# A change to a kernel

A Trainium2 kernel in Tile. Each change is traced through the code before it is run; then its result is given, and at the end why.

## The inputs

From the reference program:

~~~python
D_MODEL = 1024
BATCH = 1
SEQ = 1024
DEPTH = 2
DEC_BATCH = 1
DEC_SEQ = 32
PAST_LEN = 512
CHUNK = 64
Q_BLOCK = 128
N_MIXERS = 2
N_SSD = (DEPTH + 1) // 2
N_SB = DEPTH // 2
SSD_EXPAND = 2
D_INNER = SSD_EXPAND * D_MODEL
SSD_HEADDIM = 64
SSD_HEADS = D_INNER // SSD_HEADDIM
SSD_GROUPS = 8
SSD_HPG = SSD_HEADS // SSD_GROUPS
SSD_STATE = 128
SSD_CONV = 4
CONV_DIM = D_INNER + 2 * SSD_GROUPS * SSD_STATE
D_IN_PROJ = 2 * D_INNER + 2 * SSD_GROUPS * SSD_STATE + SSD_HEADS
SB_HEADS = 16
SB_HEADDIM = D_MODEL // SB_HEADS
SB_SCALE = 1.0 / math.sqrt(SB_HEADDIM)
D_FF = 4 * D_MODEL
EPS = 1e-6
kernel_name = 'hybrid_ssd_stickbreaking_stream_step'
_first_inputs = setup_inputs
_narrow_inputs = setup_inputs
~~~

The reference program's inputs, by name, type and shape:

~~~text
x_prompt: float32 [1, 1024, 1024]
x_sample: float32 [1, 32, 1024]
state_ssm: float32 [1, 1, 32, 64, 128]
state_conv: float32 [1, 1, 3, 4096]
cache_k: float32 [1, 1, 512, 16, 64]
cache_v: float32 [1, 1, 512, 16, 64]
norm_mix: float32 [2, 1024]
norm_mlp: float32 [2, 1024]
ssd_in_w: float32 [1, 1024, 6176]
ssd_conv_w: float32 [1, 4, 4096]
ssd_conv_b: float32 [1, 4096]
ssd_dt_bias: float32 [1, 32]
ssd_a_log: float32 [1, 32]
ssd_d: float32 [1, 32]
ssd_norm_w: float32 [1, 2048]
ssd_out_w: float32 [1, 2048, 1024]
sb_qkv_w: float32 [1, 1024, 3072]
sb_q_gain: float32 [1, 64]
sb_k_gain: float32 [1, 64]
sb_out_w: float32 [1, 1024, 1024]
mlp_up: float32 [2, 1024, 4096]
mlp_down: float32 [2, 4096, 1024]
~~~

## The kernel

This version passes the check below. Parts that the changes do not touch are left out, as marked.

~~~python
from contextlib import ExitStack
import concourse.bass as bass
import concourse.tile as tile
from concourse import mybir
from concourse._compat import with_exitstack
F32 = mybir.dt.float32
F32R = mybir.dt.float32r
BF16 = mybir.dt.bfloat16
AF = mybir.ActivationFunctionType
ALU = mybir.AluOpType
PSUM = bass.MemoryType.PSUM
D = 1024
SEQ = 1024
DEC = 32
T = SEQ + DEC
KD = D // 128
NG = 3
GW = T // NG
GRP = [slice(g * GW, (g + 1) * GW) for g in range(NG)]
EPS = 1e-6
PAST = 512
C_ONES = 0
C_BLK = 128
C_ID = 256
C_MASK = 384
C_NMIX = 512
C_NMLP = C_NMIX + 16
C_CW = C_NMLP + 16
C_CB = C_CW + 128
C_SC = C_CB + 32
C_DTB = C_SC + 96
C_AL = C_DTB + 1
C_DS = C_AL + 1
C_NW = C_DS + 16
C_QG = C_NW + 16
# ... lines 36 to 47 stand in the diff
    while j < m:
        side[j]()
        j += 1
def late(make, n):
    box = []
    def go(i):
        if i == 0:
            box.extend(make())
            assert len(box) == n, len(box)
        box[i]()
    return [lambda i=i: go(i) for i in range(n)]
@with_exitstack
def hybrid_step(ctx: ExitStack, tc: tile.TileContext, xt, cst, cbf, w_in, w_out, w_up0, w_dn0, w_qkv, w_o,
                w_up1, w_dn1, ssm0, ck, cv, y_o, pssm_o, sssm_o, conv_o, pk_o, v_o):
    nc = tc.nc
    ve, sc, gp, te = nc.vector, nc.scalar, nc.gpsimd, nc.tensor
    dma = nc.sync.dma_start
    cp = ctx.enter_context(tc.tile_pool(name="cp", bufs=1))
    ap = ctx.enter_context(tc.tile_pool(name="ap", bufs=1))
    wp = ctx.enter_context(tc.tile_pool(name="wp", bufs=2))
    hx = ctx.enter_context(tc.tile_pool(name="hx", bufs=1))
    dp = ctx.enter_context(tc.tile_pool(name="dp", bufs=1, space=bass.MemoryType.DRAM))
    cs = cp.tile([128, NC_COLS], F32, name="cs", tag="cs")
    cb16 = cp.tile([128, 320], BF16, name="cb16", tag="cb16")
    ident = cs[:, C_ID:C_ID + 128]
    ones = cs[:, C_ONES:C_ONES + 128]
    blk = cs[:, C_BLK:C_BLK + 128]
    def col(c, n=1):
        return cs[:, c:c + n]
    rstd = ap.tile([128, T], F32, name="rstd", tag="rstd")
    xg = {}
    def load_w(src, name, split=True):
        if isinstance(src, bass.AP):
            st = wp.tile([128, 1024], F32, name=f"ws_{name}", tag="ws", bufs=2)
            dma(st, src)
            if not split:
                return st
        else:
            st = src
        hi = wp.tile([128, 1024], F32R, name=f"wh_{name}", tag="wh", bufs=3)
        lo = wp.tile([128, 1024], F32R, name=f"wl_{name}", tag="wl", bufs=3)
# ... lines 89 to 95 stand in the diff
            box["w"] = w() if callable(w) else load_w(src, name)
            box["ps"] = [pp.tile([128, 512], F32, name=f"ps_{name}_{g}", tag=tag) for g in range(NG)]
        def kstep(k):
            if k == 0:
                start()
            wh, wl = box["w"]
            xh, xl = xs[k]
            c = k * (1024 // nk) + f0
            for i, (a, b) in enumerate(((wh, xh), (wh, xl), (wl, xh))):
                for g in range(NG):
                    te.matmul(box["ps"][g][:, :GW], a[:, c:c + 128], b[:, GRP[g]],
                              start=(k == 0 and i == 0), stop=(k == nk - 1 and i == 2))
            if k == nk - 1:
                if mid:
                    mid()
                for g in range(NG):
                    evac(g, box["ps"][g][:, :GW])
        def gstep(g, k0):
            if k0 == 0:
                if g == 0:
# ... lines 116 to 131 stand in the diff
            f()
    def xsplit(d, x, gain, name):
        h = ap.tile([128, T], F32R, name=f"xh_{name}", tag=f"xh{d}")
        l = ap.tile([128, T], F32R, name=f"xl_{name}", tag=f"xl{d}")
        if gain is None:
            sc.activation(h, x, AF.Copy)
            ve.tensor_tensor(l, x, h.bitcast(F32), op=ALU.subtract)
        else:
            sc.activation(h, x, AF.Copy, scale=gain)
            ve.scalar_tensor_tensor(l, x, gain, h.bitcast(F32), op0=ALU.mult, op1=ALU.subtract)
        xg[d] = (h, l)
# ... lines 143 to 148 stand in the diff
        ve.scalar_tensor_tensor(q, m, -0.5, q, op0=ALU.mult, op1=ALU.mult)
        ve.scalar_tensor_tensor(out, q, 1.5, out, op0=ALU.add, op1=ALU.mult)
    def colsum(pp, tag, lhs, x, name):
        out = []
        for g in range(NG):
            ps = pp.tile([128, 512], F32, name=f"ss_{name}{g}", tag=tag)
            te.matmul(ps[:, :GW], lhs, x[:, GRP[g]], start=True, stop=True)
            out.append(ps)
        return out
    class Norm:
        def __init__(self, gain_col, tp, name, tag="sq", bufs=2):
            self.tp, self.name, self.gain, self.tag, self.bufs = tp, name, gain_col, tag, bufs
            self.n = 0
        def scratch(self, name):
            return self.tp.tile([128, T], F32, name=f"{name}_{self.name}", tag=self.tag, bufs=self.bufs)
        def add(self, d, x, sq=None, add=None):
            xsplit(d, x, col(self.gain + d), f"{self.name}{d}")
            s = self.scratch(f"sq{d}") if self.n else rstd
            if sq is gp:
                gp.tensor_tensor(s, x, x, op=ALU.mult)
            else:
                sc.activation(s, x, AF.Square)
            if self.n:
                (add or (ve if self.n == KD - 1 else gp)).tensor_tensor(rstd, rstd, s, op=ALU.add)
            self.n += 1
        def finish(self, pp, tag="g"):
            newton(colsum(pp, tag, ones, rstd, self.name), D, rstd, self.scratch("m"), self.scratch("q"))
    def ssd_layer():
# ... lines 177 to 179 left out
        st = ExitStack()
        with st:
            sp = st.enter_context(tc.tile_pool(name="sp", bufs=1))
            qp = st.enter_context(tc.tile_pool(name="qp", bufs=2))
            first = ExitStack()
            pg = first.enter_context(tc.tile_pool(name="p0", bufs=8, space=PSUM))
# ... lines 186 to 190 left out
            nm = Norm(C_NMIX, qp, "n0", tag="cv")
            for d in range(KD):
                x = hx.tile([128, T], F32, name=f"x0_{d}", tag=f"h{d}")
                dma(x, xt[d])
                if d == 0:
                    dma(cs, cst)
                nm.add(d, x, gp if d % 2 else sc, ve)
            dma(cb16, cbf)
# ... lines 199 to 205 left out
            v, dt, u, s, s2, q, acs, rs = (P32(n) for n in ("dtv", "dt", "dtu", "dts", "dts2", "dtq", "acs", "rs"))
            ve.memset(v[:, 256:SW], 0.0)
            def dt_evac(g, ps):
                t0, t1 = g * GW, (g + 1) * GW
                for sg in range(5):
                    lo, hi = max(256 * sg, t0), min(256 * sg + 256, t1, T)
                    if lo < hi:
                        p0, c0 = (32 * sg, lo - 256 * sg) if sg < 4 else (0, lo - 768)
                        ve.tensor_tensor(v[p0:p0 + 32, c0:c0 + hi - lo], ps[96:128, lo - t0:hi - t0],
                                         rstd[96:128, lo:hi], op=ALU.mult)
            def dt_chain():
                na = qp.tile([128, 1], F32, name="na", tag="na", bufs=1)
                sc.activation(na, col(C_AL), AF.Exp)
                sc.activation(v, v, AF.Identity, bias=col(C_DTB))
                sc.activation(u, v, AF.Abs)
                sc.activation(u, u, AF.Exp, scale=-1.0)
# ... lines 222 to 266 left out
            def conv_tile(g, kind):
# ... lines 268 to 272 left out
                def evac(gi, ps):
# ... lines 274 to 286 left out
                    a = qp.tile([128, T + 6], F32, name=f"cv_{g}{kind}", tag="cv", bufs=2)
# ... lines 288 to 298 left out
            def z_tile(g, j):
                fi = 6 * g + 4 + j
                box = {}
                def slot():
                    if g == 7:
                        return hx.tile([128, T], F32, name=f"z_{g}{j}", tag=f"h{j}")
                    return qp.tile([128, T], F32, name=f"z_{g}{j}", tag=f"z{j}", bufs=1)
                def evac(gi, ps):
# ... lines 307 to 311 left out
                        t = qp.tile([128, T + 6], F32, name=f"zt_{g}{j}", tag="cv", bufs=2)
# ... lines 313 to 316 left out
            def scan_thunks(g):
                out = []
                box = {}
                def stage_a(c):
                    w = 128 if c < 8 else 32
                    tk = slice(128 * c, 128 * c + w)
                    B, C, x0, x1 = (slots[g, k] for k in ("B", "C", "x0", "x1"))
                    ab = qp.tile([128, 4, 128], F32, name=f"ab_{g}_{c}", tag="ab", bufs=3)
                    dma(ab[:, :, :w], acs_d[4 * g:4 * g + 4, tk].partition_broadcast(128))
                    A = pa.tile([128, 512], F32, name=f"pa_{g}_{c}", tag="pa", bufs=2)
                    te.matmul(A[0:w, 0:w], B[:, tk], C[:, tk], start=True, stop=True)
                    te.transpose(A[0:w, 128:256], x0[:, tk], ident)
                    te.transpose(A[0:w, 256:384], x1[:, tk], ident)
                    te.transpose(A[0:w, 384:512], B[:, tk], ident)
                    cbm = qp.tile([128, 128], F32, name=f"cbm_{g}_{c}", tag="cbm")
                    ve.tensor_tensor(cbm[0:w, :w], A[0:w, 0:w], cs[0:w, C_MASK:C_MASK + w], op=ALU.mult)
                    L = qp.tile([128, 4, 128], F32, name=f"L_{g}_{c}", tag="L")
                    for h in range(4):
                        ve.tensor_scalar(L[0:w, h, :w], ab[0:w, h, :w], naT[0:w, c, 4 * g + h:4 * g + h + 1], 0.0,
                                         op0=ALU.add, op1=ALU.min)
                    sc.activation(L[0:w, :, :w], L[0:w, :, :w], AF.Exp)
                    ve.tensor_tensor(L[0:w, :, :w], L[0:w, :, :w], cbm[0:w, None, :w].to_broadcast([w, 4, w]), op=ALU.mult)
                    xd = qp.tile([128, 2, 256], F32, name=f"xd_{g}_{c}", tag="xd")
                    xv = A[0:w, 128:384].rearrange("p (h d) -> p h d", d=64)
                    for i, src in enumerate((dtT, ddT)):
                        ve.tensor_tensor(xd[0:w, i, :].rearrange("p (h d) -> p h d", d=64), xv,
                                         src[0:w, c, 4 * g:4 * g + 4, None].to_broadcast([w, 4, 64]), op=ALU.mult)
                    bt = qp.tile([128, 128], F32, name=f"bt_{g}_{c}", tag="bt")
                    sc.activation(bt[0:w, :], A[0:w, 384:512], AF.Copy)
                    if c > 0:
                        sc.activation(ab[:, :, :w], ab[:, :, :w], AF.Exp)
                        gp.tensor_tensor(ab[:, :, :w], ab[:, :, :w],
                                         C[:, None, tk].to_broadcast([128, 4, w]), op=ALU.mult)
                    box[c] = (L, xd, bt, ab)
                def stage_b(c):
                    w = 128 if c < 8 else 32
                    tk = slice(128 * c, 128 * c + w)
                    L, xd, bt, ce = box.pop(c)
                    if c == 8:
                        h = qp.tile([128, 256], F32, name=f"h0_{g}", tag="hst", bufs=3)
                        dma(h, ssm0[g])
                    elif c == 0:
                        h = None
                    else:
                        h = box["h"]
                    Bp = pa.tile([128, 512], F32, name=f"pb_{g}_{c}", tag="pb", bufs=2)
                    te.matmul(Bp[:, 256:512], bt[0:w, :], xd[0:w, 1, :], start=True, stop=True)
                    for hd in range(4):
                        o = Bp[64 * (hd % 2):64 * (hd % 2) + 64, 128 * (hd // 2):128 * (hd // 2) + w]
                        te.matmul(o, xd[0:w, 0, 64 * hd:64 * hd + 64], L[0:w, hd, :w], start=True, stop=(h is None))
                        if h is not None:
                            te.matmul(o, h[:, 64 * hd:64 * hd + 64], ce[:, hd, :w], start=False, stop=True)
                    hn = qp.tile([128, 256], F32, name=f"h_{g}_{c}", tag="hst", bufs=3)
                    if h is None:
                        ve.tensor_copy(hn, Bp[:, 256:512])
                    else:
                        ht = qp.tile([128, 256], F32, name=f"ht_{g}_{c}", tag="ht", bufs=1)
                        gp.tensor_tensor(ht.rearrange("p (h d) -> p h d", d=64), h.rearrange("p (h d) -> p h d", d=64),
                                         een[:, 4 * g:4 * g + 4, c, None].to_broadcast([128, 4, 64]), op=ALU.mult)
                        ve.tensor_tensor(hn, ht, Bp[:, 256:512], op=ALU.add)
                    for j in range(2):
                        x = slots[g, f"x{j}"]
                        ve.scalar_tensor_tensor(x[:, tk], x[:, tk], col(C_DS + 2 * g + j), Bp[:, 128 * j:128 * j + w],
                                                op0=ALU.mult, op1=ALU.add)
                    box["h"] = hn
                    if c == 7:
                        dma(pssm_o[g], hn)
                    if c == 8:
                        dma(sssm_o[g], hn)
                for c in range(9):
                    out.append(lambda c=c: stage_a(c))
                    if c > 0:
                        out.append(lambda c=c: stage_b(c - 1))
                out.append(lambda: stage_b(8))
                return out
            def gate(g):
                ys = [slots[g, f"x{j}"] for j in range(2)]
                box = {}
                def scratch(n):
                    return qp.tile([128, T + 6], F32, name=f"{n}_{g}", tag="cv", bufs=2)[:, :T]
                def a():
                    box["s"] = [scratch(f"gs{j}") for j in range(2)]
                    for j in range(2):
                        gp.tensor_tensor(ys[j], ys[j], slots[g, f"z{j}"], op=ALU.mult)
                        sc.activation(box["s"][j], ys[j], AF.Square)
                    gp.tensor_tensor(box["s"][0], box["s"][0], box["s"][1], op=ALU.add)
                def b():
                    m = qp.tile([128, T], F32, name=f"gm_{g}", tag="gm", bufs=1)
                    newton(colsum(pa, "pb", ones, box["s"][0], f"g{g}"), 256, box["s"][1], m, box["s"][0])
                def c():
                    for j in range(2):
                        ve.scalar_tensor_tensor(ys[j], ys[j], col(C_NW + 2 * g + j), box["s"][1],
                                                op0=ALU.mult, op1=ALU.mult)
                        dma(yn_d[2 * g + j], ys[j])
                return [a, b, c]
            run(gemm(None, [xg[k] for k in range(KD)], pg, dt_evac, "dt", w=lambda: w48, mid=lambda: nm.finish(pg)))
            run(conv_tile(0, "B"))
            run(conv_tile(0, "C"))
            dt_chain()
            run(conv_tile(0, "x0"))
            run(conv_tile(0, "x1"))
            dt_tokens()
            first.close()
            pg = st.enter_context(tc.tile_pool(name="pg", bufs=4, space=PSUM, reuse_waits="tile"))
            pa = st.enter_context(tc.tile_pool(name="pa", bufs=2, space=PSUM, reuse_waits="tile"))
            for g in range(8):
                main, side = [], scan_thunks(g)
                gt = gate(g - 1) if g > 0 else []
                if g > 0:
                    main += z_tile(g - 1, 0) + z_tile(g - 1, 1)
                if g < 7:
                    for k in ("B", "C", "x0", "x1"):
                        main += gt[0:1] + conv_tile(g + 1, k)
# ... lines 430 to 436 stand in the diff
            X = load_x(xt, (2, 3, 4, 5, 0, 1, 6, 7))
            main = []
            for b in range(2):
                main += late(lambda b=b: down_block(w_out[b], load_o(yn_d, b, sp, lambda i: f"pre{i % 2}", 1), X, pg,
# ... lines 441 to 455 stand in the diff
            if j == 0:
                box["w"] = load_w(src[dpair], f"{name}_{dpair}")
            return box["w"]
        for dpair in range(4):
# ... lines 460 to 466 stand in the diff
    def mlp(X, w_up, w_dn, mp, pp, name, done):
        mids = {}
        def up(f):
            def evac(g, ps):
                if g == 0:
                    mids[f] = (mp.tile([128, T], F32R, name=f"mh_{name}{f}", tag="mh", bufs=6),
                               mp.tile([128, T], F32R, name=f"ml_{name}{f}", tag="ml", bufs=6))
                h, l = mids[f]
                v = mp.tile([128, GW], F32, name=f"v_{name}{f}{g}", tag="v", bufs=3)
                ve.scalar_tensor_tensor(v, ps, 0.0, rstd[:, GRP[g]], op0=ALU.max, op1=ALU.mult)
                sc.activation(h[:, GRP[g]], v, AF.Square)
                gp.tensor_tensor(v, v, v, op=ALU.mult)
                ve.tensor_tensor(l[:, GRP[g]], v, h[:, GRP[g]].bitcast(F32), op=ALU.subtract)
            run(gemm(w_up[f], [xg[k] for k in range(KD)], pp, evac, f"u{name}{f}"))
        for f in range(6):
            up(f)
        for b in range(8):
            run(down_block(w_dn[b], [mids[4 * b + i] for i in range(4)], X, pp, f"d{name}{b}",
# ... lines 485 to 559 stand in the diff
                r = slice(64 * h, 64 * h + 64)
# ... lines 561 to 567 stand in the diff
                        te.matmul(z[:, :nn], a[r, qb], b[r, kc], start=(t == 0), stop=(t == 2 and pc < nz - 1))
# ... lines 569 to 645 stand in the diff
        for d in range(KD):
            dma(X[d], src[d])
        return X
    def load_o(src, b, tp, tag, bufs=2, mids=False):
        xs = []
        for i in range(4):
            y = tp.tile([128, T], F32, name=f"yl_{tp.name}{b}{i}", tag=tag(i) if callable(tag) else tag, bufs=bufs)
            dma(y, src[4 * b + i])
            if mids:
                xs.append((tp.tile([128, T], F32R, name=f"yh_{tp.name}{b}{i}", tag="mh", bufs=6),
                           tp.tile([128, T], F32R, name=f"yo_{tp.name}{b}{i}", tag="ml", bufs=6)))
                sc.activation(xs[i][0], y, AF.Copy)
                ve.tensor_tensor(xs[i][1], y, xs[i][0].bitcast(F32), op=ALU.subtract)
            else:
                xsplit(4 * (b % 2) + i, y, None, f"y{b}{i}")
                xs.append(xg[4 * (b % 2) + i])
        return xs
# ... lines 663 to 670 stand in the diff
            run(down_block(w_out[b], load_o(yn_d, b, mp, "sq", mids=b == 3), X, pp, f"o{b}",
                           (lambda d: nm.add(d, X[d])) if b == 3 else None))
        nm.finish(pp)
        def done(d):
            dma(x_d[d], X[d])
            nm2.add(d, X[d])
# ... lines 677 to 685 stand in the diff
        mlp(X, w_up1, w_dn1, mp, pp, "b", lambda d: dma(y_o[d], X[d]))
def _layout(i):
    import ml_dtypes
    import numpy as np
    def tiles(w, kt, fw):
        k, f = w.shape
        a = w.reshape(k // (128 * kt), kt, 128, f // fw, fw).transpose(0, 3, 2, 1, 4)
        return np.ascontiguousarray(a.reshape(k // (128 * kt), f // fw, 128, kt * fw))
    def cols(v):
        return v.reshape(-1, 128).T
    a = {}
    x = np.concatenate([i["x_prompt"][0], i["x_sample"][0]], axis=0)
    a["xt"] = np.ascontiguousarray(x.T).reshape(KD, 128, T)
# ... lines 699 to 706 left out
    c[:, C_CW:C_CW + 128] = i["ssd_conv_w"][0].reshape(4, 32, 128).transpose(2, 1, 0).reshape(128, 128)
    c[:, C_CB:C_CB + 32] = cols(i["ssd_conv_b"])
    c[:, C_SC:C_SC + 96] = i["state_conv"][0, 0].reshape(3, 32, 128).transpose(2, 1, 0).reshape(128, 96)
# ... lines 710 to 713 left out
    c[:, C_QG] = np.tile(i["sb_q_gain"][0], 2)
    c[:, C_KG] = np.tile(i["sb_k_gain"][0], 2)
    a["cst"] = c
    b = np.zeros((128, 320), np.float32)
    b[:, 0:128] = np.eye(128)
    b[:, 128:256] = np.where(r[None] >= r[:, None], -1e30, 0.0)
    b[:64, 256:288] = np.where(r[None, :32] >= r[:64, None] % 32, -1e30, 0.0)
    a["cbf"] = b.astype(ml_dtypes.bfloat16)
    w = i["ssd_in_w"][0]
    f = []
    for g in range(8):
        for s in (4096 + 128 * g, 5120 + 128 * g, 2048 + 256 * g, 2176 + 256 * g, 256 * g, 256 * g + 128):
            f.append(w[:, s:s + 128])
# ... lines 727 to 733 stand in the diff
        a[f"w_up{l}"] = tiles(i["mlp_up"][l], 8, 128)[0]
        a[f"w_dn{l}"] = tiles(i["mlp_down"][l], 4, 256)
    a["ssm0"] = np.ascontiguousarray(i["state_ssm"][0, 0].reshape(8, 256, 128).transpose(0, 2, 1))
    a["ck"] = np.ascontiguousarray(i["cache_k"][0, 0].reshape(PAST, D).T).reshape(8, 128, PAST)
    a["cv"] = np.ascontiguousarray(i["cache_v"][0, 0].reshape(4, 128, 8, 128).transpose(2, 1, 0, 3))
    return a
_INS = ["xt", "cst", "cbf", "w_in", "w_out", "w_up0", "w_dn0", "w_qkv", "w_o", "w_up1", "w_dn1", "ssm0", "ck", "cv"]
_OUTS = {"y": (KD, 128, T), "pssm": (8, 128, 256), "sssm": (8, 128, 256), "conv": (128, 32, 6),
         "pk": (8, 128, T), "v": (8, 128, T)}
def kernel(**inputs):
# ... lines 744 to 749 left out
    for n in _INS:
        arrays[f"in_{n}"] = lay[n]
        args.append(nc.dram_tensor(f"in_{n}", lay[n].shape, mybir.dt.from_np(lay[n].dtype), kind="ExternalInput").ap())
    for n, s in _OUTS.items():
        args.append(nc.dram_tensor(f"out_{n}", s, F32, kind="ExternalOutput").ap())
# ... lines 755 to 758 left out
def _unlay(o):
    import numpy as np
    c = np.ascontiguousarray
    def tokens(a):
        return a.reshape(D, T).T
    y, k, v = tokens(o["y"]), tokens(o["pk"]), tokens(o["v"])
    conv = o["conv"].transpose(2, 1, 0).reshape(6, 4096)
    ps, ss = (c(o[n].transpose(0, 2, 1)).reshape(1, 1, 32, 64, 128) for n in ("pssm", "sssm"))
    heads = (1, 1, -1, 16, 64)
    return (c(y[None, :SEQ]), c(y[None, SEQ:]), ps, c(conv[None, None, 0:3]),
            c(k[:SEQ]).reshape(heads), c(v[:SEQ]).reshape(heads), ss, c(conv[None, None, 3:6]),
            c(k[SEQ:]).reshape(heads), c(v[SEQ:]).reshape(heads))
~~~

## The check

Each version is built for the chip and then run in the instruction-level simulator with its race detector on. The run must end, and the outputs must be finite and agree with the reference within bounds. A version can fail by a data race, a semaphore race, a deadlock, NaN or inf, wrong values, a read of memory that it has not written, or a refusal by the build. The simulator fills memory that was never written with NaN and refuses most reads of bytes that still belong to an earlier tile. Tile gives a tile its slot at its first write; tiles of one tag take their slots in the order in which the code first writes them, while other ready work may be reordered; a deadlock over slots is found when the kernel is built. The race detector takes semaphore waits and drains, with what follows from them, as order. Queue order serves between TensorE's matmuls and transposes, except in the row-tile case below; on another engine it does not order a compute instruction's write after an earlier compute instruction's read, whatever the distance. It also counts as data races, when nothing orders them, two engines on one PSUM bank and 32-partition quadrant, reads included; two matmuls from different row tiles of one tiling mode into one bank and quadrant; and two Pool instructions in which different Q7 cores both read or both write the same 16 partitions, the cores being counted from each operand's start partition. A wait on an engine's compute instruction covers its earlier compute instructions. Most reads of SBUF or PSUM bytes last written under another tensor's name are refused, padding included.

## Change 1, to the kernel above

~~~diff
--- before.py
+++ after.py
@@ -36,12 +36,12 @@
 C_KG = C_QG + 1
 C_HALF = C_KG + 1
 NC_COLS = C_HALF + 4
-def weave(main, side):
+def weave(main, side, lead=0):
     n, m = len(main), len(side)
     j = 0
     for i, f in enumerate(main):
         f()
-        want = (i + 1) * m // n
+        want = max(i + 1 - lead, 0) * m // (n - lead)
         while j < want:
             side[j]()
             j += 1
@@ -89,7 +89,7 @@
         sc.activation(hi, st, AF.Copy)
         ve.tensor_tensor(lo, st, hi.bitcast(F32), op=ALU.subtract)
         return hi, lo
-    def gemm(src, xs, pp, evac, name, f0=0, w=None, tag="g", gmajor=False, mid=None):
+    def gemm(src, xs, pp, evac, name, f0=0, w=None, tag="g", gmajor=False, mid=None, step=4):
         box = {}
         nk = len(xs)
         def start():
@@ -116,16 +116,16 @@
                     box["w"] = w() if callable(w) else load_w(src, name)
                 box["ps"] = pp.tile([128, 512], F32, name=f"ps_{name}_{g}", tag=tag)
             wh, wl = box["w"]
-            for k in range(k0, min(k0 + 4, nk)):
+            for k in range(k0, min(k0 + step, nk)):
                 xh, xl = xs[k]
                 c = k * (1024 // nk) + f0
                 for i, (a, b) in enumerate(((wh, xh), (wh, xl), (wl, xh))):
                     te.matmul(box["ps"][:, :GW], a[:, c:c + 128], b[:, GRP[g]],
                               start=(k == 0 and i == 0), stop=(k == nk - 1 and i == 2))
-            if k0 + 4 >= nk:
+            if k0 + step >= nk:
                 evac(g, box["ps"][:, :GW])
         if gmajor:
-            return [lambda g=g, k=k: gstep(g, k) for g in range(NG) for k in range(0, nk, 4)]
+            return [lambda g=g, k=k: gstep(g, k) for g in range(NG) for k in range(0, nk, step)]
         return [lambda k=k: kstep(k) for k in range(nk)]
     def run(thunks):
         for f in thunks:
@@ -143,6 +143,8 @@
     def newton(pss, n, out, m, q):
         for g, ps in enumerate(pss):
             ve.tensor_scalar(m[:, GRP[g]], ps[:, :GW], 1.0 / n, EPS, op0=ALU.mult, op1=ALU.add)
+        rsqrt(m, out, q)
+    def rsqrt(m, out, q):
         sc.activation(out, m, AF.Ln)
         sc.activation(out, out, AF.Exp, scale=-0.5)
         sc.activation(q, out, AF.Square)
@@ -430,7 +432,7 @@
                         gt = gt[1:]
                 else:
                     main += gt[0:1] + z_tile(7, 0) + gt[1:2] + z_tile(7, 1) + gt[2:3]
-                weave(main, side)
+                weave(main, side, 4)
             dma(conv_o, cvo)
             gt = gate(7)
             gt[0]()
@@ -441,15 +443,15 @@
                                                     f"o{b}", gmajor=True), 24)
             run(main[:5] + gt[1:2] + main[5:10] + gt[2:] + main[10:])
         return yn_d, X
-    def mlp_pools(st, name):
+    def mlp_pools(st, stp, name):
         mp = st.enter_context(tc.tile_pool(name=f"mp{name}", bufs=2, reuse_waits="tile"))
-        pp = st.enter_context(tc.tile_pool(name=f"pp{name}", bufs=8, space=PSUM, reuse_waits="tile"))
+        pp = stp.enter_context(tc.tile_pool(name=f"pp{name}", bufs=8, space=PSUM, reuse_waits="tile"))
         return mp, pp
     def accum(X, d):
         def f(g, ps):
             ve.tensor_tensor(X[d][:, GRP[g]], X[d][:, GRP[g]], ps, op=ALU.add)
         return f
-    def down_block(src, xs, X, pp, name, done=None, gmajor=False):
+    def down_block(src, xs, X, pp, name, done=None, gmajor=False, step=4):
         out = []
         box = {}
         def weights(dpair, j):
@@ -460,7 +462,7 @@
             for j in range(2):
                 d = 2 * dpair + j
                 out += gemm(None, xs, pp, accum(X, d), f"{name}_{d}", f0=128 * j,
-                            w=lambda dpair=dpair, j=j: weights(dpair, j), gmajor=gmajor)
+                            w=lambda dpair=dpair, j=j: weights(dpair, j), gmajor=gmajor, step=step)
                 if done:
                     out.append(lambda d=d: done(d))
         return out
@@ -485,75 +487,94 @@
                            done if b == 7 else None))
             for f in range(4 * b + 6, min(4 * b + 10, 32)):
                 up(f)
-    def attention(o_d, x_d, aa):
+    def attention(o_d, x_d, aa, pp, close_pp):
         at = aa.enter_context(tc.tile_pool(name="at", bufs=2, reuse_waits="tile"))
-        pg = aa.enter_context(tc.tile_pool(name="atg", bufs=2, space=PSUM, reuse_waits="tile"))
-        pz = aa.enter_context(tc.tile_pool(name="atz", bufs=3, space=PSUM, reuse_waits="tile"))
-        pw = aa.enter_context(tc.tile_pool(name="atw", bufs=2, space=PSUM, reuse_waits="tile"))
-        po = aa.enter_context(tc.tile_pool(name="ato", bufs=1, space=PSUM, reuse_waits="tile"))
+        pools = {}
         xs = [xg[k] for k in range(KD)]
         data = {}
-        def project(hp, j):
+        extras = []
+        done = [0]
+        def project(hp, j, first=False):
             box = {}
-            nm = f"{'qkv'[j]}{hp}"
+            nm = f"{'kqv'[j]}{hp}"
+            pt, tag = (pp, "g") if first else (pools["w"], "w")
             def evac(g, ps):
                 if g == 0:
                     box["r"] = at.tile([128, T], F32, name=f"raw_{nm}", tag="raw", bufs=3)
                 ve.tensor_tensor(box["r"][:, GRP[g]], ps, rstd[:, GRP[g]], op=ALU.mult)
                 if g == NG - 1:
-                    (finish_v if j == 2 else finish_qk)()
-            def finish_v():
+                    parts = vparts() if j == 2 else qkparts()
+                    if first:
+                        run(parts)
+                    else:
+                        parts[0]()
+                        extras.extend((done[0] + (3 if j == 2 else 6), f) for f in parts[1:])
+            def vparts():
                 r = box["r"]
-                dma(v_o[hp], r)
                 V = at.tile([128, 9, 128], F32, name=f"V_{hp}", tag="V", bufs=2)
-                for c0, n in ((0, 4), (4, 4), (8, 1)):
-                    ps = pw.tile([128, 4, 128], F32, name=f"vt_{hp}{c0}", tag="w")
+                data[hp, "V"] = V
+                def tr(c0, n):
+                    ps = pt.tile([128, 4, 128], F32, name=f"vt_{hp}{c0}", tag=tag)
                     w = 32 if c0 == 8 else 128
                     for c in range(c0, c0 + n):
                         te.transpose(ps[0:w, c - c0, :], r[:, 128 * c:128 * c + w], ident)
                     sc.activation(V[0:w, c0:c0 + n, :], ps[0:w, :n, :], AF.Copy)
-                data[hp, "V"] = V
-            def finish_qk():
+                    if c0 == 8:
+                        data[hp, "ready"] = True
+                return [lambda: dma(v_o[hp], r), lambda: tr(0, 4), lambda: tr(4, 4), lambda: tr(8, 1)]
+            def qkparts():
                 r = box["r"]
-                sq = at.tile([128, T], F32, name=f"sq_{nm}", tag="p", bufs=2)
+                sq = at.tile([128, T], F32, name=f"sq_{nm}", tag="sq", bufs=1)
                 m = at.tile([128, T], F32, name=f"hm_{nm}", tag="hm", bufs=1)
                 rs = at.tile([128, T], F32, name=f"rs_{nm}", tag="rs", bufs=1)
-                sc.activation(sq, r, AF.Square)
-                newton(colsum(pw, "w", blk, sq, nm), 64, rs, m, sq)
-                ve.scalar_tensor_tensor(r, r, col(C_QG if j == 0 else C_KG), rs, op0=ALU.mult, op1=ALU.mult)
-                h = hx.tile([128, SEQ], F32R, name=f"h_{nm}", tag=f"h{4 * (hp % 2) + 2 * j}")
-                l = hx.tile([128, SEQ], F32R, name=f"l_{nm}", tag=f"h{4 * (hp % 2) + 2 * j + 1}")
-                sc.activation(h, r[:, :SEQ], AF.Copy)
-                ve.tensor_tensor(l, r[:, :SEQ], h.bitcast(F32), op=ALU.subtract)
-                data[hp, j] = (h, l)
-                if j == 1:
-                    dma(pk_o[hp], r)
-                    ks = at.tile([128, DEC], F32, name=f"ks_{hp}", tag="ks", bufs=2)
-                    ve.tensor_copy(ks, r[:, SEQ:])
-                    data[hp, "ks"] = ks
-                else:
-                    qs = at.tile([128, 2 * DEC], F32, name=f"qs_{hp}", tag="qs", bufs=2)
-                    gp.memset(qs, 0.0)
-                    ve.tensor_copy(qs[0:64, 0:DEC], r[0:64, SEQ:])
-                    ve.tensor_copy(qs[64:128, DEC:], r[64:128, SEQ:])
-                    data[hp, "qs"] = qs
-            return gemm(w_qkv[3 * hp + j], xs, pg, evac, nm, gmajor=True)
-        def attend(hp):
-            box = {}
-            def stick(z, W, np_, nm):
-                p = at.tile([128, T], F32, name=f"p_{nm}", tag="p", bufs=2)
-                b = at.tile([128, T], F32, name=f"b_{nm}", tag="b", bufs=2)
-                c = 0
-                for ps, w in z:
-                    sc.activation(p[0:np_, c:c + w], ps[0:np_, :w], AF.Sigmoid, scale=-0.125)
-                    sc.activation(b[0:np_, c:c + w], ps[0:np_, :w], AF.Sigmoid, scale=0.125)
-                    c += w
-                ve.tensor_tensor_scan(p[0:np_, 1:W][:, ::-1], p[0:np_, 1:W][:, ::-1], p[0:np_, 1:W][:, ::-1], 1.0,
-                                      op0=ALU.mult, op1=ALU.bypass)
-                gp.tensor_tensor(b[0:np_, 0:W - 1], b[0:np_, 0:W - 1], p[0:np_, 1:W], op=ALU.mult)
-                return b
-            def stage_a(i, h):
-                (qh, ql), (kh, kl) = data[hp, 0], data[hp, 1]
+                def stat(g):
+                    ps = pt.tile([128, 512], F32, name=f"ss_{nm}{g}", tag=tag)
+                    te.matmul(ps[:, :GW], blk, sq[:, GRP[g]], start=True, stop=True)
+                    ve.tensor_scalar(m[:, GRP[g]], ps[:, :GW], 1.0 / 64, EPS, op0=ALU.mult, op1=ALU.add)
+                    if g == NG - 1:
+                        rest()
+                def rest():
+                    rsqrt(m, rs, sq)
+                    ve.scalar_tensor_tensor(r, r, col(C_KG if j == 0 else C_QG), rs, op0=ALU.mult, op1=ALU.mult)
+                    h = hx.tile([128, SEQ], F32R, name=f"h_{nm}", tag=f"h{4 * (hp % 2) + 2 * j}")
+                    l = hx.tile([128, SEQ], F32R, name=f"l_{nm}", tag=f"h{4 * (hp % 2) + 2 * j + 1}")
+                    sc.activation(h, r[:, :SEQ], AF.Copy)
+                    ve.tensor_tensor(l, r[:, :SEQ], h.bitcast(F32), op=ALU.subtract)
+                    data[hp, j] = (h, l)
+                    if j == 0:
+                        dma(pk_o[hp], r)
+                        ks = at.tile([128, DEC], F32, name=f"ks_{hp}", tag="ks", bufs=2)
+                        ve.tensor_copy(ks, r[:, SEQ:])
+                        data[hp, "ks"] = ks
+                    else:
+                        qs = at.tile([128, 2 * DEC], F32, name=f"qs_{hp}", tag="qs", bufs=2)
+                        gp.memset(qs, 0.0)
+                        ve.tensor_copy(qs[0:64, 0:DEC], r[0:64, SEQ:])
+                        ve.tensor_copy(qs[64:128, DEC:], r[64:128, SEQ:])
+                        data[hp, "qs"] = qs
+                return [lambda: sc.activation(sq, r, AF.Square)] + [lambda g=g: stat(g) for g in range(NG)]
+            return gemm(w_qkv[3 * hp + j], xs, pp if first else pools["g"], evac, nm, gmajor=not first, step=1)
+        def stick(z, W, np_, nm):
+            p = at.tile([128, SEQ], F32, name=f"p_{nm}", tag="p", bufs=2)
+            b = at.tile([128, SEQ], F32, name=f"b_{nm}", tag="b", bufs=3)
+            c = 0
+            for ps, w in z:
+                sc.activation(p[0:np_, c:c + w], ps[0:np_, :w], AF.Sigmoid, scale=-0.125)
+                sc.activation(b[0:np_, c:c + w], ps[0:np_, :w], AF.Sigmoid, scale=0.125)
+                c += w
+            ve.tensor_tensor_scan(p[0:np_, 1:W][:, ::-1], p[0:np_, 1:W][:, ::-1], p[0:np_, 1:W][:, ::-1], 1.0,
+                                  op0=ALU.mult, op1=ALU.bypass)
+            gp.tensor_tensor(b[0:np_, 0:W - 1], b[0:np_, 0:W - 1], p[0:np_, 1:W], op=ALU.mult)
+            return b
+        class Unit:
+            def __init__(self, hp, i, h):
+                self.hp, self.i, self.h = hp, i, h
+                self.cost = 0.375 * (i + 1) + 0.1
+                self.pieces = [(c0, min(4, i + 1 - c0)) for c0 in range(0, i + 1, 4)]
+                self.ps, self.wt = {}, {}
+            def scores(self):
+                hp, i, h = self.hp, self.i, self.h
+                (kh, kl), (qh, ql) = data[hp, 0], data[hp, 1]
                 W = 128 * (i + 1)
                 nz = 1 if W <= 512 else 2
                 n = W // nz
@@ -561,7 +582,7 @@
                 qb = slice(128 * i, 128 * i + 128)
                 zs = []
                 for pc in range(nz):
-                    z = pz.tile([128, 512], F32, name=f"z_{hp}{i}{h}{pc}", tag="z")
+                    z = pools["z"].tile([128, 512], F32, name=f"z_{hp}{i}{h}{pc}", tag="z")
                     nn = max(n, 256)
                     kc = slice(pc * n, pc * n + nn)
                     for t, (a, b) in enumerate(((qh, kh), (qh, kl), (ql, kh))):
@@ -569,77 +590,125 @@
                     if pc == nz - 1:
                         te.matmul(z[:, n - 128:n], cb16[:, 0:128], cb16[:, 128:256], start=False, stop=True)
                     zs.append((z, n))
-                box[i, h] = stick(zs, W, 128, f"{hp}{i}{h}")
-            def stage_b(i, h):
-                b = box.pop((i, h))
+                self.b = stick(zs, W, 128, f"{hp}{i}{h}")
+            def transposes(self, c0, n):
+                nm = f"{self.hp}{self.i}{self.h}{c0}"
+                ps = pools["w"].tile([128, 4, 128], F32, name=f"wt_{nm}", tag="w")
+                for c in range(n):
+                    te.transpose(ps[:, c, :], self.b[:, 128 * (c0 + c):128 * (c0 + c) + 128], ident)
+                wt = at.tile([128, 4, 128], F32, name=f"wts_{nm}", tag="wt", bufs=3)
+                if c0 == 0:
+                    sc.activation(wt[:, :n, :], ps[:, :n, :], AF.Copy)
+                else:
+                    ve.tensor_copy(wt[:, :n, :], ps[:, :n, :])
+                self.wt[c0] = wt
+            def products(self, c0, n):
+                hp, i, h = self.hp, self.i, self.h
                 V = data[hp, "V"]
-                if h == 0:
-                    box["o"] = po.tile([128, 512], F32, name=f"o_{hp}{i}", tag="o")
-                o = box["o"]
-                for c0 in range(0, i + 1, 4):
-                    n = min(4, i + 1 - c0)
-                    ps = pw.tile([128, 4, 128], F32, name=f"wt_{hp}{i}{h}{c0}", tag="w")
-                    for c in range(n):
-                        te.transpose(ps[:, c, :], b[:, 128 * (c0 + c):128 * (c0 + c) + 128], ident)
-                    wt = at.tile([128, 4, 128], F32, name=f"wts_{hp}{i}{h}{c0}", tag="wt", bufs=3)
-                    if c0 == 0:
-                        sc.activation(wt[:, :n, :], ps[:, :n, :], AF.Copy)
-                    else:
-                        ve.tensor_copy(wt[:, :n, :], ps[:, :n, :])
-                    for c in range(n):
-                        te.matmul(o[64 * h:64 * h + 64, :128], V[:, c0 + c, 64 * h:64 * h + 64], wt[:, c, :],
-                                  start=(c0 + c == 0), stop=(c0 + c == i))
-                if h == 1:
-                    sc.activation(data[hp, "O"][:, 128 * i:128 * i + 128], o[:, :128], AF.Copy)
-            def sample_a():
+                if h == 0 and c0 == 0:
+                    data[hp, "o"] = pools["o"].tile([128, 512], F32, name=f"o_{hp}{i}", tag="o")
+                o = data[hp, "o"]
+                for c in range(n):
+                    te.matmul(o[64 * h:64 * h + 64, :128], V[:, c0 + c, 64 * h:64 * h + 64], self.wt[c0][:, c, :],
+                              start=(c0 + c == 0), stop=(c0 + c == i))
+                if h == 1 and c0 + n == i + 1:
+                    O = data[hp, "O"]
+                    sc.activation(O[:, 128 * i:128 * i + 128], o[:, :128], AF.Copy)
+                    if i == 7:
+                        dma(o_d[hp], O)
+        class Sample:
+            cost = 4.0
+            pieces = [(0, 5)]
+            def __init__(self, hp):
+                self.hp = hp
+            def scores(self):
+                hp = self.hp
                 data[hp, "O"] = at.tile([128, T], F32, name=f"O_{hp}", tag="O", bufs=1)
                 k = at.tile([128, PAST], F32, name=f"ck_{hp}", tag="ck", bufs=1)
                 dma(k, ck[hp])
-                c = at.tile([128, 4, 128], F32, name=f"cv_{hp}", tag="cvs", bufs=1)
-                dma(c, cv[hp])
-                box["cv"] = c
-                z0 = pz.tile([128, 512], F32, name=f"zs_{hp}", tag="z")
-                z1 = pz.tile([128, 512], F32, name=f"zt_{hp}", tag="z")
+                self.cv = at.tile([128, 4, 128], F32, name=f"cv_{hp}", tag="cvs", bufs=1)
+                dma(self.cv, cv[hp])
+                z0 = pools["z"].tile([128, 512], F32, name=f"zs_{hp}", tag="z")
+                z1 = pools["z"].tile([128, 512], F32, name=f"zt_{hp}", tag="z")
                 qs = data[hp, "qs"]
                 te.matmul(z0[0:64, :PAST], qs, k, start=True, stop=True)
                 te.matmul(z1[0:64, :DEC], qs, data[hp, "ks"], start=True, stop=False)
                 te.matmul(z1[0:64, :DEC], cb16[:, 0:64], cb16[:, 256:288], start=False, stop=True)
-                box["s"] = stick([(z0, PAST), (z1, DEC)], PAST + DEC, 64, f"s{hp}")
-            def sample_b():
-                b = box.pop("s")
-                ps = pw.tile([128, 8, 64], F32, name=f"wt_s{hp}", tag="w")
+                self.b = stick([(z0, PAST), (z1, DEC)], PAST + DEC, 64, f"s{hp}")
+            def transposes(self, c0, n):
+                hp = self.hp
+                ps = pools["w"].tile([128, 8, 64], F32, name=f"wt_s{hp}", tag="w")
                 for c in range(5):
                     w = 128 if c < 4 else DEC
-                    te.transpose(ps[0:w, c, :], b[0:64, 128 * c:128 * c + w], ident[0:64, 0:64])
-                wt = at.tile([128, 5, 64], F32, name=f"wts_s{hp}", tag="wt", bufs=3)
-                sc.activation(wt[:, 0:4, :], ps[:, 0:4, :], AF.Copy)
-                sc.activation(wt[0:DEC, 4, :], ps[0:DEC, 4, :], AF.Copy)
-                o = po.tile([128, 512], F32, name=f"o_s{hp}", tag="o")
+                    te.transpose(ps[0:w, c, :], self.b[0:64, 128 * c:128 * c + w], ident[0:64, 0:64])
+                self.wt = at.tile([128, 5, 64], F32, name=f"wts_s{hp}", tag="wt", bufs=3)
+                sc.activation(self.wt[:, 0:4, :], ps[:, 0:4, :], AF.Copy)
+                sc.activation(self.wt[0:DEC, 4, :], ps[0:DEC, 4, :], AF.Copy)
+            def products(self, c0, n):
+                hp, wt = self.hp, self.wt
+                o = pools["o"].tile([128, 512], F32, name=f"o_s{hp}", tag="o")
                 for c in range(4):
-                    te.matmul(o[:, :64], box["cv"][:, c, :], wt[:, c, :], start=(c == 0), stop=False)
+                    te.matmul(o[:, :64], self.cv[:, c, :], wt[:, c, :], start=(c == 0), stop=False)
                 te.matmul(o[:, :64], data[hp, "V"][0:DEC, 8, :], wt[0:DEC, 4, :], start=False, stop=True)
                 O = data[hp, "O"]
                 for h in range(2):
                     r = slice(64 * h, 64 * h + 64)
                     sc.activation(O[r, SEQ:], o[r, DEC * h:DEC * h + DEC], AF.Copy)
-            units = [(sample_a, sample_b)]
-            for i in range(8):
-                for h in range(2):
-                    units.append((lambda i=i, h=h: stage_a(i, h), lambda i=i, h=h: stage_b(i, h)))
-            out = []
-            for n, (a, _) in enumerate(units):
-                out.append(a)
-                if n:
-                    out.append(units[n - 1][1])
-            out.append(units[-1][1])
-            out.append(lambda: dma(o_d[hp], data[hp, "O"]))
-            return out
         for j in range(3):
-            run(project(0, j))
-        for hp in range(7):
-            weave(project(hp + 1, 0) + project(hp + 1, 1) + project(hp + 1, 2), attend(hp))
-        X = load_x(x_d, range(8))
-        weave(down_block(w_o[0], load_o(o_d, 0, at, "raw", 3), X, pg, "p0", gmajor=True), attend(7))
+            run(project(0, j, True))
+        close_pp()
+        for n, b in (("g", 2), ("z", 3), ("w", 2), ("o", 1)):
+            pools[n] = aa.enter_context(tc.tile_pool(name=f"at{n}", bufs=b, space=PSUM, reuse_waits="tile"))
+        units = []
+        for hp in range(8):
+            units += [Sample(hp)] + [Unit(hp, i, h) for i in range(8) for h in range(2)]
+        per = len(units) // 8
+        STEP = 0.447
+        X = []
+        def fill(steps, n):
+            for _ in range(min(n, len(steps))):
+                while extras and extras[0][0] <= done[0]:
+                    extras.pop(0)[1]()
+                    if steps:
+                        steps.pop(0)()
+                        done[0] += 1
+                if steps:
+                    steps.pop(0)()
+                    done[0] += 1
+        with tc.manual_schedule(engines={mybir.EngineType.PE}):
+            units[0].scores()
+            units[1].scores()
+            for hp in range(8):
+                mine = units[per * hp:per * hp + per]
+                if hp < 7:
+                    steps = project(hp + 1, 0) + project(hp + 1, 1) + project(hp + 1, 2)
+                else:
+                    X += load_x(x_d, range(8))
+                    steps = down_block(w_o[0], load_o(o_d, 0, at, "raw", 3), X, pools["g"], "p0", gmajor=True, step=1)
+                later = steps[48:] if hp == 7 else []
+                steps = steps[:48] if hp == 7 else steps
+                all_steps, given, spent = len(steps), 0, 0.0
+                total = sum(u.cost for u in mine) + STEP * all_steps
+                for n, u in enumerate(mine):
+                    if per * hp + n + 2 < len(units):
+                        units[per * hp + n + 2].scores()
+                    spent += u.cost
+                    want = round((total * (n + 1) / per - spent) / STEP)
+                    k = max(0, min(want, all_steps) - given)
+                    given += k
+                    tail = min(k, 2 * len(u.pieces))
+                    fill(steps, k - tail)
+                    for pc in u.pieces:
+                        u.transposes(*pc)
+                    for pc in u.pieces:
+                        fill(steps, 2 if tail else 0)
+                        while (u.hp, "ready") not in data:
+                            extras.pop(0)[1]()
+                        u.products(*pc)
+                steps += later
+                fill(steps, len(steps))
+            for _, f in extras:
+                f()
         return X
     def load_x(src, order):
         X = [hx.tile([128, T], F32, name=f"X_{src.tensor.name}{d}", tag=f"h{order[d]}") for d in range(KD)]
@@ -663,8 +732,9 @@
     yn_d, X = ssd_layer()
     x_d = dp.tile([KD, 128, T], F32, name="x_d", tag="x_d")
     o_d = dp.tile([KD, 128, T], F32, name="o_d", tag="o_d")
+    stp = ExitStack()
     with ExitStack() as st:
-        mp, pp = mlp_pools(st, "a")
+        mp, pp = mlp_pools(st, stp, "a")
         nm = Norm(C_NMLP, mp, "n1")
         nm2 = Norm(C_NMIX + 8, mp, "n2")
         for b in range(2, 4):
@@ -677,9 +747,9 @@
         mlp(X, w_up0, w_dn0, mp, pp, "a", done)
         nm2.finish(pp)
     with ExitStack() as st:
-        X = attention(o_d, x_d, st)
+        X = attention(o_d, x_d, st, pp, stp.close)
     with ExitStack() as st:
-        mp, pp = mlp_pools(st, "b")
+        mp, pp = mlp_pools(st, st, "b")
         nm = Norm(C_NMLP + 8, mp, "n3")
         run(down_block(w_o[1], load_o(o_d, 1, mp, "sq", mids=True), X, pp, "p1", lambda d: nm.add(d, X[d])))
         nm.finish(pp)
@@ -727,7 +797,7 @@
     f.append(w[:, 6048:6176])
     a["w_in"] = tiles(np.concatenate(f, axis=1), 8, 128)[0]
     a["w_out"] = tiles(i["ssd_out_w"][0], 4, 256)
-    qkv = i["sb_qkv_w"][0].reshape(D, 3, 8, 128).transpose(0, 2, 1, 3).reshape(D, 3 * D)
+    qkv = i["sb_qkv_w"][0].reshape(D, 3, 8, 128)[:, [1, 0, 2]].transpose(0, 2, 1, 3).reshape(D, 3 * D)
     a["w_qkv"] = tiles(qkv, 8, 128)[0]
     a["w_o"] = tiles(i["sb_out_w"][0], 4, 256)
     for l in range(2):
~~~

### Trace

1. The hunks in order.
   - `weave` gains `lead`.
   - `gemm` gains `step`, with thunks of `step` k-tiles.
   - `newton` is split, its tail becoming `rsqrt(m, out, q)`.
   - The ssd weave uses lead 4.
   - `mlp_pools` enters the PSUM pool on `stp`.
   - `down_block` passes `step`.
   - `attention` is rewritten: K, Q, V order; first projection in `pp` tag "g"; deferred `extras`; tags sq/1, p/2 and b/3 at SEQ width; PSUM pools g2, z3, w2, o1; `Unit` and `Sample`; PE under `manual_schedule`; hp 7 split at 48 steps.
   - The driver closes `stp` inside attention.
   - `_layout` permutes the qkv columns to `[1, 0, 2]`.

2. `weave`: can side thunks be lost? At the last i, `max(n - lead, 0) * m // (n - lead)` = m, so all run. For g=0, four `conv_tile` lists make n much larger than 4. Side work only starts later. scan g still ends before iteration g+1, whose `gate(g)` needs it. Closed.

3. `gemm` with step=1 and nk=8: three groups of 8 give 24 thunks. k0=0 has start at i=0. k0=7 has k=7, i=2 as stop, and `k0 + step >= nk` evacuates once. For `down_block` nk=4, so 12 thunks per d and 96 in all. Default 4 leaves the ssd caller's slices of `main` unchanged.

4. Layout: `[:, [1, 0, 2]]` on the axis of 3 gives K, Q, V per head pair. j=0 uses `C_KG`, writes `pk_o` and makes ks; j=1 uses `C_QG` and makes qs. `scores` unpacks `(kh, kl), (qh, ql) = data[hp, 0], data[hp, 1]`. All consistent.

5. Pools. `pp` holds 8 banks while project(0) runs. K takes 3 gemm tiles and 3 stat tiles of tag "g"; V takes 3 plus 3. `close_pp()` comes before the new pools, 2+3+2+1 = 8 banks. SBUF pool `mp` is closed while `pp` still stands, but they are different memories, and `at` opens after `mp` has closed.

6. SBUF during attention, bytes per partition.
   - cs: NC_COLS = 840, 3360. cb16: 640. rstd: 4224. xh and xl: 16·4224 = 67584. ws: 8192. wh and wl: 24576. hx: 8·4224 = 33792. Subtotal 142368.
   - `at`: raw 12672, V 9216, sq, hm, rs 12672, p 8192, b 12288, wt 6144, O 4224, ck 2048, cvs 2048, ks 256, qs 512. Subtotal 70272.
   - Total 212640. The Trainium skill's page on SBUF gives about 208 KiB usable, so only about 200 bytes remain. Tags in unseen lines could matter, but those lines sit mostly in the ssd part, whose `sp` and `qp` close with `st`. At width T, p and b would add 640 and exceed the limit; the SEQ width is what makes it fit. W reaches only 1024, and 544 for Sample, so the narrower tiles are in bounds.

7. Does `scores` ever find `data` missing? Cost per hp is 4.0 + 2·(0.375·36 + 0.8) = 32.6; 72 steps add 32.184; total 64.784, 3.811 per unit. Targets: n=0: below 0, so 0; n=1: 7; n=2: 15; n=5: 34; n=8: 49; n=12: 64; n=14: 69; n=15: 70; n=16: 72. Next-hp Sample scores come at n=15, since n+2=17. Q ends at step 48 with `done` at 47 on its evac, so its extras fall due at 53 and each pop is followed by a step; `rest` has run by about 55. `fill` can only run ahead of `given`, never behind. At n=15 at least 69 steps are done, so qs, ks, K and Q exist.

8. V's extras fall due at count 74, past the 72 of that hp. At n=0 of the next hp, k=0, and `while (u.hp, "ready") not in data: extras.pop(0)[1]()` runs the three `tr` calls before `products`. `tr(8,1)` sets ready. K's and Q's extras are already out, so the list holds exactly V's three. For hp 0, `run(parts)` set ready.

9. PE is in written order: can a slot wait on a later PE instruction?
   - b has 3 slots: units n, n+1, n+2. `scores(n+2)` needs the slot of n-1, whose transposes are earlier in PE order.
   - z has 3: a two-bank unit needs only the ACT sigmoids of earlier ones, which need p (freed by the Pool multiply) and b.
   - w has 2: each is evacuated by ACT or DVE, to wt, m or V. wt has 3 and a unit holds at most two; older ones were read by earlier products.
   - o has 1: h=0 and h=1 of one i are consecutive in products, and Sample's o is consumed before them. h=0 and h=1 fill different quadrants, so the start flags do not clear each other.
   - O has 1: first written in `Sample.products(hp)`, after the i=7 DMA was issued for hp-1.
   - sq, hm, rs have 1: K's `rest` (about step 31) precedes Q's Square (step 48).
   No cycle.

10. hp 7 is the riskiest. `load_x(x_d, range(8))` puts X[4..7] on h4..h7, still holding K and Q of hp 7, whose last scores come at n=14. A down matmul whose evac needs X[4] ahead of those scores would lock PE through the two "g" banks. Steps given during the units are `steps[:48]`, 12 per d, so d=0..3 only; X[0..3] sit on h0..h3, freed after hp 6. `later` runs after all units. Closed.

11. `load_o(..., "raw", 3)` comes before V7's transposes are written: yl2 needs a slot that raw V7, yl0 or yl1 frees. V7's release depends on all of V7's accessors, and the `tr` calls come at n=0, where the target is below zero, so no down step precedes them in PE order. yl2 then arrives before the d=0 matmuls that need it. yl3 takes a slot freed by V7 or after an `xsplit`; xh0..xh3 are free because hp 6 ended with `fill(steps, len(steps))`.

12. Bytes never written? O gets columns 0..1023 from 8 Units and SEQ onward from Sample before the `i == 7` DMA. V's chunk 8 is read only on rows 0..31. m is fully written by `stat(0..2)` before `rsqrt`. z for i=0 multiplies 256 columns of fully written kh.

13. Collisions. Row tiles 0..63 and 64..127 (h=0, 1) write different z tiles, and a bank is reused only after the ACT reads, which the Trainium skill's PSUM rule asks to be semaphore-guarded. Pool operands start at partition 0, so no cores cross.

14. Weighing: no fault was found. The riskiest new access is the `accum` into X[4..7] under fixed PE order, closed by `later = steps[48:] if hp == 7 else []`. The remaining doubts are the thin SBUF margin and non-nested pool closing. The forecast is a pass.

Verdict before the run: it passes the check (chance of passing: 82 in 100).

### Result

The version passed the check.

## Why change 1 passed

A near version deadlocked:

~~~text
DeadlockException: Deadlock detected!
Tile X_x_d_86424_21663 (needed by I-21671, InstDMACopy from kernel.py::713) is waiting for a slot of tag 'h4' of pool 'hx' (bufs=1); all of that tag's slots are held by h_k7_21100.
Tile X_x_d_86425_21664 (needed by I-21672, InstDMACopy from kernel.py::713) is waiting for a slot of tag 'h5' of pool 'hx' (bufs=1); all of that tag's slots are held by l_k7_21101.
Tile X_x_d_86426_21665 (needed by I-21673, InstDMACopy from kernel.py::713) is waiting for a slot of tag 'h6' of pool 'hx' (bufs=1); all of that tag's slots are held by h_q7_21328.
[cut]
~~~

From that version to this one:

~~~diff
--- before.py
+++ after.py
@@ -686,6 +686,8 @@
                     X += load_x(x_d, range(8))
                     steps = down_block(w_o[0], load_o(o_d, 0, at, "raw", 3), X, pools["g"], "p0", gmajor=True, step=1)
-                total = sum(u.cost for u in mine) + STEP * len(steps)
+                later = steps[48:] if hp == 7 else []
+                steps = steps[:48] if hp == 7 else steps
                 all_steps, given, spent = len(steps), 0, 0.0
+                total = sum(u.cost for u in mine) + STEP * all_steps
                 for n, u in enumerate(mine):
                     if per * hp + n + 2 < len(units):
@@ -704,4 +706,5 @@
                             extras.pop(0)[1]()
                         u.products(*pc)
+                steps += later
                 fill(steps, len(steps))
             for _, f in extras:
~~~

The easiest place to break is the last head pair. `load_x(x_d, range(8))` puts X[4] to X[7] into tags h4 to h7, which hold K and Q of pair 7 (`h{4 * (hp % 2) + 2 * j}`). The last scores that read them are issued at n=14. TensorE runs in the written order under `manual_schedule`.

In the near version all 96 down steps were spread over the 17 units. Total cost was 32.6 + 96·0.447 = 75.5, so about 86 steps were due by n=13. Counted from 0, steps 48 to 59 belong to d=4, in three groups of four; its first evacuation, at step 51, adds into X[4]. With two "g" banks, TensorE stops at d=4's third group (step 56), before the last scores are issued. Those scores would free h4, hence the cycle. The message names it: X[4] waits for tag `'h4'`, held by `h_k7_21100`, and likewise `l_k7` and `h_q7`.

`steps = steps[:48] if hp == 7 else steps` leaves only d=0 to 3 among the units. X[0] to X[3] use h0 to h3, last read by pair 6. `steps += later` runs the rest after every score. The deciding rule comes from the code and the message: with bufs=1, TensorE work that depends on a slot's next tile must stand in the fixed order after the matmuls that read the tile holding the slot.

On a chip. No chip run of this version is shown, and a pass in the simulator leaves that open.

The trace in hindsight. Step 10 decided it, naming the X[4] cycle through the two "g" banks and the 48-step split that prevents it. The step targets (7, 15, 34, 49, 64, 69, 70, 72) and the SBUF sum 212640 recount. The pass settles step 14's two doubts for the build: the space fits, and closing `pp` after `mp` is accepted. Step 2's "much larger than 4" rests on the left-out `conv_tile` body, and step 6's "mostly in the ssd part" is a guess about left-out tags.

To carry over. When filler work is interleaved into a fixed TensorE order, find the first filler step whose evacuation needs a one-slot tag still held by operands of later matmuls, and check that the schedule places it after their last reader.
